# A change to a kernel

A Trainium2 kernel in raw Bass. Each change is traced through the code before it is run; then its result is given, and at the end why.

## The inputs

From the reference program:

~~~python
D_MODEL = 1024
BATCH = 1
SEQ = 128
DEPTH = 2
DEC_BATCH = 1
DEC_SEQ = 1024
PAST_LEN = 128
GRID_W = 64
N_BRANCH = 3
NA_HEADS = 8
NA_HEAD_DIM = 64
NA_WIDTH = NA_HEADS * NA_HEAD_DIM
NA_WIN_ROWS = 8
NA_WIN_COLS = 16
FNET_GROUPS = 4
FNET_GROUP_DIM = 128
FNET_WIDTH = FNET_GROUPS * FNET_GROUP_DIM
DIFF_HEADS = 4
DIFF_QK_DIM = 64
DIFF_V_DIM = 2 * DIFF_QK_DIM
DIFF_WIDTH = DIFF_HEADS * DIFF_V_DIM
BRANCH_WIDTH = 512
IN_WIDTH = 4 * NA_WIDTH + 2 * FNET_WIDTH + 4 * DIFF_WIDTH + N_BRANCH * D_MODEL
ROPE_BASE = 10000.0
EPS = 1e-6
Q_BLOCK = 128
NEG_INF = -1e30
kernel_name = "hybrid_diffusion_na_fnet_diffattn_step"
F32 = jnp.float32
_drawn_inputs = setup_inputs
def setup_inputs(seed: int = 0) -> dict:
    key = jax.random.key(seed)
    ks = jax.random.split(key, 24)
    n = jax.random.normal
    D = D_MODEL
    return {
        "x_prompt": n(ks[0], (BATCH, SEQ, D), F32),
        "x_sample": n(ks[1], (DEC_BATCH, DEC_SEQ, D), F32),
        "cache_na_k": n(ks[2], (DEC_BATCH, DEPTH, NA_HEADS, PAST_LEN, NA_HEAD_DIM), F32),
        "cache_na_v": n(ks[3], (DEC_BATCH, DEPTH, NA_HEADS, PAST_LEN, NA_HEAD_DIM), F32),
        "cache_diff_k": n(ks[4], (DEC_BATCH, DEPTH, DIFF_HEADS, PAST_LEN, 2 * DIFF_QK_DIM), F32),
        "cache_diff_v": n(ks[5], (DEC_BATCH, DEPTH, DIFF_HEADS, PAST_LEN, DIFF_V_DIM), F32),
        "c": n(ks[6], (DEC_BATCH, D), F32),
        "c_ctx": n(ks[7], (D,), F32),
        "norm_g": 1.0 + 0.02 * n(ks[8], (DEPTH, D), F32),
        "w_mod": 0.5 * D ** -0.5 * n(ks[9], (DEPTH, D, 3 * D), F32),
        "b_mod": 0.01 * n(ks[10], (DEPTH, 3 * D), F32),
        "w_in": D ** -0.5 * n(ks[11], (DEPTH, D, IN_WIDTH), F32),
        "na_rpb": 0.1 * n(ks[12], (DEPTH, NA_HEADS, 2 * NA_WIN_ROWS - 1, 2 * NA_WIN_COLS - 1), F32),
        "fnet_w": FNET_WIDTH ** -0.5 * n(ks[13], (DEPTH, FNET_WIDTH, FNET_WIDTH), F32),
        "diff_lq1": 0.1 * n(ks[14], (DEPTH, DIFF_QK_DIM), F32),
        "diff_lk1": 0.1 * n(ks[15], (DEPTH, DIFF_QK_DIM), F32),
        "diff_lq2": 0.1 * n(ks[16], (DEPTH, DIFF_QK_DIM), F32),
        "diff_lk2": 0.1 * n(ks[17], (DEPTH, DIFF_QK_DIM), F32),
        "diff_subln_g": 1.0 + 0.02 * n(ks[18], (DEPTH, DIFF_V_DIM), F32),
        "w_branch": BRANCH_WIDTH ** -0.5 * n(ks[19], (DEPTH, N_BRANCH, BRANCH_WIDTH, D), F32),
        "w_out": D ** -0.5 * n(ks[20], (DEPTH, D, D), F32),
        "final_g": 1.0 + 0.02 * n(ks[21], (D,), F32),
    }
def setup_inputs(seed=0):
    import zlib
    import numpy as np
    out = dict(_drawn_inputs(seed))
    spreads = {}
    factors = {'cache_na_k': 6.031,
     'cache_na_v': 5.075,
     'cache_diff_k': 4.796,
     'cache_diff_v': 4.496,
     'norm_g': 2.93,
     'b_mod': 4.14,
     'na_rpb': 39.32,
     'diff_lq1': 4.379,
     'diff_lk1': 5.297,
     'diff_lq2': 4.386,
     'diff_lk2': 6.101,
     'diff_subln_g': 8.0,
     'final_g': 7.519}
    for name, (base, spread) in spreads.items():
        noise = np.random.default_rng([zlib.crc32(name.encode()), seed]).standard_normal(out[name].shape)
        drawn = base * np.exp(spread * noise) if base else spread * noise
        out[name] = jnp.asarray(drawn.astype(out[name].dtype))
    for name, factor in factors.items():
        out[name] = (out[name] * factor).astype(out[name].dtype)
    return out
~~~

## The kernel

This version passes the check below. Parts that the changes do not touch are left out, as marked.

~~~python
import math
from collections import namedtuple
import numpy as np
import concourse.bass as bass
from concourse import mybir
F32 = mybir.dt.float32
F32R = mybir.dt.float32r
ALU = mybir.AluOpType
ACT = mybir.ActivationFunctionType
AX = mybir.AxisListType
P = 128
DEPTH = 2
D = 1024
KT = D // P
TL = 1024
TC = 128
T = TL + TC
# ... lines 18 to 21 left out
PAST = 128
# ... lines 23 to 25 left out
HEADS = 4
BW = 512
BK = BW // P
# ... lines 29 to 37 stand in the diff
                out += [("u", l, ph, g) for g in range(HEADS)]
                out += [(r, l, ph, m) for m in range(HEADS) for r in "zw"]
                continue
            for p in range(HEADS):
# ... lines 42 to 51 stand in the diff
CHUNK = {c: i for i, c in enumerate(STREAM)}
SPLIT = [c for c in STREAM if c[0] != "m"]
SPLIT_NO = {c: i for i, c in enumerate(SPLIT)}
JOBS = [c for c in SPLIT if c[0] != "g"]
JOB_NO = {c: i for i, c in enumerate(JOBS)}
def chunk_k(c):
    return BK if c[0] in "wb" else KT
# ... lines 59 to 70 left out
def na_tiles(t):
    if t == LT:
        return [(0, P, LT)]
    lo, n, _ = window(t)
    nk = n * GW
    tiles = [(P * j, P * j + P, lo // 2 + j) for j in range(4)] + [(nk, nk + PAST, TILES)]
    return tiles + ([(512, nk, lo // 2 + 4)] if nk > 512 else [])
def build(nc, x_prompt, x_sample, cache_na_k, cache_na_v, cache_diff_k, cache_diff_v, cvec, norm_g, w_mod,
          b_mod, w_in, rpb, fnet_w, lams, subln_g, w_branch, w_out, final_g, na_mask, rope, dft_c, dft_x, dft_t,
          y_prompt, y_sample, new_na_k, new_na_v, new_diff_k, new_diff_v, xs_dram, outs_dram, gates_dram):
    base = (nc.sbuf_base + 31) // 32 * 32
    TB = T * 4
    class Place:
        def __init__(self, at):
            self.at = at
        def __call__(self, name, shape, dtype=F32):
            size = int(np.prod(shape[1:])) * 4
            t = nc.alloc_sbuf_tensor_at(name, shape, dtype, offset=self.at)
            self.at += (size + 31) // 32 * 32
            return t
    keep = Place(base)
    hhi = keep("hhi", [P, KT, T], F32R)
    hlo = keep("hlo", [P, KT, T], F32R)
    wraw = keep("wraw", [P, 2, KT, P])
# ... lines 95 to 99 left out
    csil = keep("csil", [P, KT, 2])
# ... lines 101 to 113 left out
    TK = T + PAST
    pl = Place(y0)
    ysum = pl("ysum", [P, KT, T])
    assert pl.at == arena0
# ... lines 118 to 120 left out
    rstd = pl("rstd", [P, T])
    tn = pl("tn", [P, 2, T])
# ... lines 123 to 128 stand in the diff
    kkl = pl("kkl", [P, 2, TK], F32R)
    vhi = pl("vhi", [P, TILES + 1, P], F32R)
    vlo = pl("vlo", [P, TILES + 1, P], F32R)
# ... lines 132 to 135 left out
    gst = pl("gst", [P, T])
# ... lines 137 to 140 left out
    xi = pl("xi", [P, TK])
    xh = pl("xh", [P, TK], F32R)
    xl = pl("xl", [P, TK], F32R)
# ... lines 144 to 150 left out
    pl = Place(na_at)
# ... lines 152 to 155 left out
    cosT = pl("cosT", [P, TL])
    sinT = pl("sinT", [P, TL])
    assert pl.at <= nc.sbuf_usable_end, pl.at - nc.sbuf_usable_end
    pl = Place(na_at)
    xi_d = pl("xi_d", [P, TK])
    xh_d = pl("xh_d", [P, TK], F32R)
    xl_d = pl("xl_d", [P, TK], F32R)
# ... lines 163 to 170 stand in the diff
    fth = pl("fth", [P, T])
    fzs = pl("fzs", [P, T])
# ... lines 173 to 190 left out
    pl = Place(arena0 + KT * TB)
    pl.at += 3 * TB
    oraw = pl("oraw", [P, 2, T])
    gth = pl("gth", [P, 3, T])
    assert pl.at <= nc.sbuf_usable_end, pl.at - nc.sbuf_usable_end
    xold = nc.alloc_sbuf_tensor_at("xold", [P, 2, T], F32, offset=arena0 + KT * TB + 3 * TB)
    pl = Place(y0)
    fg = pl("fg", [P, D])
    yb = pl("yb", [P, 2, D])
    junk = pl("junk", [P, D])
    fss = pl("fss", [P, 2, 4])
    pl = Place(y0)
    lamraw = nc.alloc_sbuf_tensor_at("lamraw", [P, DEPTH, 4, 64], F32, offset=base)
    lammul = nc.alloc_sbuf_tensor_at("lammul", [P, DEPTH, 2, 64], F32, offset=base + DEPTH * 4 * 64 * 4)
    ps = nc.alloc_psum_tensor("ps", [P, 8, 512], F32)
    flat = ps[:].rearrange("p b n -> p (b n)")
    def group(g):
# ... lines 208 to 214 stand in the diff
        na_s na_b na_e na_r na_p na_pt na_pth na_ptc na_pv na_o df_s df_m df_e df_p df_pt df_pth df_ptc df_pv df_o
        f_store u_pair pair_copied folded x_done q_done q_copied f_hi f_lo f_ctx
        sqo_ready sso_done sso_read rso_ready out_ready o_load0 o_load1 o_hi o_lo g_load0 g_load1 g_load2 y_added
# ... lines 218 to 223 stand in the diff
        barriers[eng] = barriers.get(eng, 0) + 1
        eng.drain().then_inc(S.bar, 1)
        eng.wait_ge(S.bar, 5 * barriers[eng])
    evacs = {"act": S.act_evac, "dve": S.dve_evac}
# ... lines 228 to 245 left out
    def loaded_no(n):
        return w_load[n % 2], 16 * (n // 2 + 1)
    with nc.Block() as block:
        @block.sync
        def _(sp):
            issued = [0]
            def weights_to(n_end):
                while issued[0] < min(n_end, len(STREAM)):
                    n = issued[0]
                    if n >= 2:
                        before = STREAM[n - 2]
                        if before[0] == "m":
                            sp.wait_ge(S.mod_used, before[1] * MODS + before[3] + 1)
                        else:
                            sp.wait_ge(S.w_lo, SPLIT_NO[before] + 1)
                    c = STREAM[n]
                    src = weight(*c).rearrange("(k p) n -> p k n", p=P)
                    sp.dma_start(wraw[:, n % 2, 0:chunk_k(c), :], src).then_inc(w_load[n % 2], 16)
                    issued[0] += 1
            def weight(kind, l, ph, i):
                def cols(w, m):
# ... lines 267 to 280 left out
            def place(n, h, lo, l, ph, p):
                sp.wait_ge(S.x_split, 2 * n + 1)
                for e in range(2):
                    for r, x in enumerate((h, lo)):
                        sp.dma_start(qq[64 * r:64 * r + 64, e, :].bitcast(F32),
                                     x[64 * e:64 * e + 64, 0:T].bitcast(F32)).then_inc(S.q_placed, 16)
                weights_to(CHUNK["v", l, ph, p] + 3)
                sp.wait_ge(S.x_split, 2 * n + 2)
# ... lines 289 to 292 left out
                                         x[64 * e:64 * e + 64, :].bitcast(F32)).then_inc(S.k_placed, 16)
                weights_to(CHUNK["z", l, ph, p] + 3)
# ... lines 295 to 301 stand in the diff
                    sp.wait_ge(S.g_store, 16 * (n + 1))
            for out, src in ((craw[:], cvec), (gcol[:], norm_g), (bcol[:], b_mod), (subg[:], subln_g)):
                sp.dma_start(out, src).then_inc(S.setup_load, 16)
            sp.dma_start(lamraw[:], lams.rearrange("(o a) b c -> o a b c", o=1).broadcast_to([P, DEPTH, 4, 64])
# ... lines 306 to 312 stand in the diff
                weights_to(CHUNK["q", l, "na", 0] + 2)
                sp.wait_ge(S.store, 16 * (l + 1))
# ... lines 315 to 354 left out
                sp.dma_start(cosT[:], rope[0]).then_inc(S.rope_load, 16)
                sp.dma_start(sinT[:], rope[1]).then_inc(S.rope_load, 16)
                for h in range(HEADS):
# ... lines 358 to 371 left out
                    gate_stores(l, "df", h)
# ... lines 373 to 378 left out
                def gate_load(i):
                    n = l * 3 * KT + i
# ... lines 381 to 395 stand in the diff
                        sp.wait_ge(S.o_lo, 3 * BK * (l + 1))
                        for m in range(2):
                            sp.dma_start(xold[:, m, :], xs_dram[m]).then_inc(x_load[m], 16)
                for m in range(KT):
                    weights_to(CHUNK["o", l, "", m] + 3)
# ... lines 401 to 412 left out
        def _(pe):
            mm = nc.tensor.matmul
            def job(c, mhi, mlo, rows_ready=None, between={}):
                s, j, kt = SPLIT_NO[c], JOB_NO[c], chunk_k(c)
                pe.wait_ge(S.w_lo, s + 1)
                if j >= 2:
                    pe.wait_ge(*evacuated(*JOBS[j - 2]))
                for k in range(kt):
                    if rows_ready is not None:
                        pe.wait_ge(rows_ready[0], rows_ready[1] + k + 1)
                    for a, b in ((whi, mhi), (whi, mlo), (wlo, mhi)):
                        for n in range(NC):
                            x = mm(ps[:, 3 * (j % 2) + n, 0:CH], a[:, s % 2, k, :], b[:, k, n * CH:(n + 1) * CH],
                                   start=(k == 0 and a is whi and b is mhi), stop=(k == kt - 1 and a is wlo))
                    if k == kt - 1:
                        x.then_inc(S.w_used, 1)
                    for step in between.get(k, ()):
                        step()
            def filler(l, ph, p, i, bank, k0=0, k1=KT):
                g, n = divmod(i, NC)
                c = ("g", l, "", FILL * (p + (HEADS if ph == "df" else 0)) + g)
                s, at = SPLIT_NO[c], 3 * (l * 3 * KT + c[3]) + n
                if n == 0 and k0 == 0:
                    pe.wait_ge(S.w_lo, s + 1)
                if at and k0 == 0:
                    pe.wait_ge(S.fil_evac, at)
# ... lines 439 to 442 left out
                if k1 == KT:
                    x.then_inc(S.w_used if n == NC - 1 else S.fil_done, 1)
# ... lines 445 to 448 left out
            def cached_keys(n):
                pe.wait_ge(S.kv_load, 32 * (n + 1))
                transposed(6, [ck[:]]).then_inc(S.ck_done, 1)
            def new_keys(n, x):
                pe.wait_ge(S.ck_used, n + 1)
                pe.wait_ge(S.x_split, 2 * n + 2)
                transposed(6, [x[:, TL + PAST:]]).then_inc(S.kc_done, 1)
# ... lines 456 to 464 left out
            def gate_job(n, l, ph, p, x, vt):
                def batch(i):
                    return lambda: values_to_rows(n, l, ph, p, vt, i)
                job(("z", l, ph, p), hhi, hlo,
                    between={1: (lambda: new_keys(n, x),), 2: (batch(0),), 3: (batch(1),), 5: (batch(2),)})
            def score(out, e, t, k0, k1):
                q = qq[:, e, t * P:(t + 1) * P]
                mm(out, q, kkh[:, e, k0:k1], start=True, stop=False)
                return mm(out, q, kkl[:, e, k0:k1], start=False, stop=True)
            pe.wait_ge(S.setup_done, 1)
            pe.wait_ge(S.xtok_ready, 32)
            for g in range(2 * TILES):
                t, half = divmod(g, 2)
                if g >= 2:
                    pe.wait_ge(S.xtok_used, g - 1)
# ... lines 480 to 489 stand in the diff
            for i in range(MODS):
                modulation(0, i)
            barrier(pe)
            for l in range(DEPTH):
                pe.wait_ge(S.sq_added, (KT - 1) * (l + 1))
                for n in range(NC):
                    x = mm(ps[:, n, 0:CH], ones[:], sqs[:, n * CH:(n + 1) * CH], start=True, stop=True)
                x.then_inc(S.ss_done, 1)
                for p in range(HEADS):
                    n, u = 2 * HEADS * l + p, l * HEADS + p
                    u0, b0 = u * 2 * TILES, u * NA_BATCHES
                    if p:
                        pe.wait_ge(S.na_b, u0)
                        pe.wait_ge(S.fil_evac, 3 * (l * 3 * KT + FILL * p))
# ... lines 504 to 544 left out
                    pe.wait_ge(S.q_placed, 64 * (n + 1))
# ... lines 546 to 549 left out
                    pe.wait_ge(*evacuated("z", l, "na", p))
                    scores(0, 1)
                    pe.wait_ge(S.v_lo, 3 * n + 3)
                    for t in range(TILES):
# ... lines 554 to 557 left out
                        probs_t(t, 1)
                        if t:
# ... lines 560 to 567 stand in the diff
                        pe.wait_ge(S.q_done, 2 * n)
                        pe.wait_ge(S.f_ctx, n)
                    if g + 1 < HEADS:
                        job(("u", l, "fn", g + 1), hhi, hlo)
# ... lines 572 to 619 left out
                for h in range(HEADS):
                    n, u = 2 * HEADS * l + HEADS + h, l * HEADS + h
                    n9, g0, o0 = u * TILES, u * (3 * LT + 1), u * 5
                    if h:
                        pe.wait_ge(S.df_e, 2 * n9)
                        pe.wait_ge(S.fil_evac, 3 * (l * 3 * KT + FILL * (HEADS + h)))
                    job(("q", l, "df", h), hhi, hlo)
                    if h:
                        values(u - 1, 4, FILL * (HEADS + h) * 3)
                    cached_keys(n)
                    job(("k", l, "df", h), hhi, hlo)
                    if h:
                        pe.wait_ge(S.ck_used, n + 1)
                        square_sums(u - 1, (0, 1))
                    job(("v", l, "df", h), hhi, hlo)
# ... lines 635 to 641 stand in the diff
                        if t == LT:
                            x = score(ps[:, 3 * m, 0:P], m, t, TL + PAST, TK)
# ... lines 644 to 659 left out
                    pe.wait_ge(S.q_placed, 64 * (n + 1))
# ... lines 661 to 665 left out
                    pe.wait_ge(*evacuated("z", l, "df", h))
# ... lines 667 to 670 left out
                    for t in range(1, TILES):
# ... lines 672 to 682 left out
                        else:
                            filler(l, "df", h, t, 7, 0, 1)
                            probs_t(t - 1, 1)
                            filler(l, "df", h, t, 7, 1, KT)
# ... lines 687 to 689 left out
                            values(u, t // 2 - 1, 3 * FILL * (HEADS + h) + t + 1)
                    probs_t(LT, 0)
# ... lines 692 to 702 stand in the diff
            for t in range(TILES):
                if t >= 2:
# ... lines 705 to 709 left out
        def _(act):
            fn = nc.scalar.activation
            split = [0]
            def split_to(s_end):
                while split[0] < min(s_end, len(SPLIT)):
                    s = split[0]
                    n, kt = CHUNK[SPLIT[s]], chunk_k(SPLIT[s])
                    act.wait_ge(*loaded_no(n))
                    if s >= 2:
                        act.wait_ge(S.w_used, s - 1)
                    fn(whi[:, s % 2, 0:kt, :], wraw[:, n % 2, 0:kt, :], ACT.Copy).then_inc(S.w_hi, 1)
                    split[0] += 1
            def projected(*c):
                split_to(SPLIT_NO[c] + 2)
                act.wait_ge(S.w_used, SPLIT_NO[c] + 1)
                return group(JOB_NO[c] % 2)
            def filled(l, ph, p, i, bank):
                g, n = divmod(i, NC)
                c = ("g", l, "", FILL * (p + (HEADS if ph == "df" else 0)) + g)
                at = l * 3 * KT + c[3]
                if n == 0:
                    split_to(SPLIT_NO[c] + 2)
                    if at:
                        act.wait_ge(S.g_store, 16 * at)
                    act.wait_ge(*evacuated("z", l, ph, p))
                if n == NC - 1:
                    act.wait_ge(S.w_used, SPLIT_NO[c] + 1)
                else:
                    act.wait_ge(S.fil_done, (NC - 1) * at + n + 1)
                fn(gst[:, n * CH:(n + 1) * CH], ps[:, bank, 0:CH], ACT.Tanh, scale=0.5).then_inc(S.fil_evac, 1)
            def keys_out(g, outs):
                for out in outs:
                    fn(by_chunk(out[:, 0:2 * CH]), g[:, 0:2], ACT.Copy)
                    fn(out[:, 2 * CH:TL], g[:, 2, 0:TL - 2 * CH], ACT.Copy)
                    x = fn(out[:, TL + PAST:], g[:, 2, TL - 2 * CH:], ACT.Copy)
                return x
            def cached_keys(n, outs):
                act.wait_ge(S.ck_done, n + 1)
                for out in outs:
                    x = fn(out[:, TL:TL + PAST], ps[:, 6, 0:P], ACT.Copy)
                x.then_inc(S.ck_used, 1)
            def gate_tanh(l, ph, p):
                g = projected("z", l, ph, p)
                at = l * 3 * KT + FILL * (p + (HEADS if ph == "df" else 0))
                if at:
                    act.wait_ge(S.g_store, 16 * at)
                fn(by_chunk(gst[:]), g, ACT.Tanh, scale=0.5).then_inc(S.th_ready, 1)
                split_to(SPLIT_NO["z", l, ph, p] + 3)
# ... lines 758 to 763 stand in the diff
                act.wait_ge(S.kc_done, n + 1)
                if n:
                    act.wait_ge(S.k_store, 32 * n)
                fn(kout[:], ps[:, 6, 0:P], ACT.Copy).then_inc(S.kc_used, 1)
                for i, (bank, a, b) in enumerate(((7, 0, 4), (6, 4, 8), (7, 8, 9))):
                    act.wait_ge(S.v_done, 3 * n + i + 1)
                    src = ps[:, bank, 0:(b - a) * P].rearrange("p (t n) -> p t n", n=P)
                    if i == 2:
                        fn(vout[:], ps[:, bank, 0:P], ACT.Copy).then_inc(S.v_out, 1)
                    fn(vhi[:, a:b, :], src, ACT.Copy).then_inc(S.v_hi, 1)
# ... lines 774 to 780 left out
            act.wait_ge(S.setup_load, 16 * 5)
# ... lines 782 to 784 left out
            act.wait_ge(S.xtok_used, 2 * TILES)
# ... lines 786 to 789 left out
            for l in range(DEPTH):
# ... lines 791 to 794 left out
                act.wait_ge(S.mod_ready, l + 1)
# ... lines 796 to 800 left out
                for p in range(HEADS):
# ... lines 802 to 806 left out
                    fn(by_chunk(xh[:, 0:T]), g, ACT.Copy, scale=0.125).then_inc(S.act_evac, 1)
                    g = projected("k", l, "na", p)
                    act.wait_ge(S.x_split, 2 * n + 1)
                    act.wait_ge(S.q_placed, 64 * (n + 1))
                    cached_keys(n, (xi, xh))
                    keys_out(g, (xi, xh)).then_inc(S.act_evac, 1)
# ... lines 813 to 831 left out
                    for t in range(TILES):
                        highs(t, 0)
                        if t + 1 < TILES:
                            exps(t + 1, 0)
                        highs(t, 1)
                        if t + 1 < TILES:
                            exps(t + 1, 1)
                        filled(l, "na", p, t, 2)
                    split_to(SPLIT_NO["g", l, "", FILL * p + FILL - 1] + 3)
                barrier(act)
                for g in range(HEADS):
                    n = l * HEADS + g
                    for gg in ((0, 1) if g == 0 else (g + 1,) if g + 1 < HEADS else ()):
                        fn(by_chunk(uT[:, gg % 2, :]), projected("u", l, "fn", gg), ACT.Copy).then_inc(S.act_evac, 1)
                    for j in range(4):
                        act.wait_ge(S.u_pair, 5 * n + j + 1)
                        fn(xcs[:, j].rearrange("p a b -> p (a b)"), ps[:, 6 + j % 2, 0:256], ACT.Copy
                           ).then_inc(S.pair_copied, 1)
                    for i in range(2):
# ... lines 851 to 854 left out
                        fn(qsb[:, i, 0:w], ps[:, 3 * (g % 2) + 1 if i == 0 else 6, 0:w], ACT.Copy).then_inc(S.q_copied, 1)
# ... lines 856 to 858 left out
                    fn(ft[:, TL:], ps[:, 7, 0:P], ACT.Copy).then_inc(S.f_ctx, 1)
                    act.drain()
                    act.wait_ge(S.q_done, 2 * n + 2)
                    fn(fhi[:, g, :], ft[:], ACT.Copy).then_inc(S.f_hi, 1)
# ... lines 863 to 869 left out
                def head_norm(n, chunks):
                    for c in chunks:
                        act.wait_ge(S.sso_done, NC * n + c + 1)
                        fn(rso[:, c * CH:(c + 1) * CH], ps[:, 6 + c % 2, 0:CH], ACT.Ln, bias=eps[:, 0:1],
                           scale=1.0 / P).then_inc(S.sso_read, 1)
                    if c == NC - 1:
                        act.drain()
# ... lines 877 to 882 stand in the diff
                    n9, g0 = u * TILES, u * (3 * LT + 1)
                    g = projected("q", l, "df", h)
                    fn(by_chunk(xi_d[:, 0:T]), g, ACT.Copy, scale=0.125).then_inc(S.act_evac, 1)
                    if h:
                        head_squares(u - 1)
# ... lines 888 to 901 stand in the diff
                    rows(n, l, "df", h)
                    gate_tanh(l, "df", h)
                    def exps(t, m):
                        nk = TC if t == LT else TL + PAST
# ... lines 906 to 911 left out
                    def highs(t, g):
# ... lines 913 to 918 left out
                        fn(aTh[:, 3 * g:3 * g + w, (t % 2) * P:(t % 2 + 1) * P],
                           ps[:, 6, 0:w * P].rearrange("p (t n) -> p t n", n=P), ACT.Copy).then_inc(S.df_pth, 1)
# ... lines 921 to 925 left out
                    for t in range(1, TILES):
# ... lines 927 to 930 left out
                        if t % 2:
                            highs(t - 1, 2)
                            exps(t + 1, 1)
                            filled(l, "df", h, t, 7)
                        else:
                            filled(l, "df", h, t, 7)
                            highs(t - 1, 2)
                            if t + 1 < TILES:
                                exps(t + 1, 1)
                    highs(LT, 0)
                    split_to(SPLIT_NO["g", l, "", FILL * (HEADS + h) + FILL - 1] + 3)
# ... lines 942 to 957 stand in the diff
                for m in range(KT):
                    split_to(SPLIT_NO["o", l, "", m] + 2)
                    if l + 1 < DEPTH:
                        act.wait_ge(*evacuated("o", l, "", m))
                        squares(l + 1, m)
                split_to(SPLIT_NO["o", l, "", KT - 1] + 3)
# ... lines 964 to 975 left out
        def _(dve):
            v = nc.vector
            ths = [0]
            dve.wait_ge(S.setup_load, 16 * 5)
# ... lines 980 to 983 left out
            v.tensor_reduce(lprod[:], lammul[:], AX.X, ALU.add).then_inc(S.lprod_ready, 1)
# ... lines 985 to 988 left out
            v.tensor_scalar(csil[:], cth[:], 0.5, None, ALU.mult).then_inc(S.csil_ready, 1)
# ... lines 990 to 993 left out
            for g in range(2 * TILES):
                t, half = divmod(g, 2)
                dve.wait_ge(S.xtok_done, g + 1)
                v.tensor_copy(xT[:, 4 * half:4 * half + 4, t * P:(t + 1) * P],
                              ps[:, g % 2, :].rearrange("p (k n) -> p k n", k=4)).then_inc(S.xtok_used, 1)
            barrier(dve)
            for l in range(DEPTH):
                dve.wait_ge(S.mod_used, (l + 1) * MODS)
# ... lines 1002 to 1007 left out
                v.tensor_scalar(mul_g[:], modr[:, 2 * KT:, :], 0.25, None, ALU.mult).then_inc(S.mod_ready, 1)
# ... lines 1009 to 1027 left out
                def silu_gate(g, tanh, out):
                    ths[0] += 1
                    dve.wait_ge(S.th_ready, ths[0])
                    v.scalar_tensor_tensor(out=by_chunk(out[:]), in0=by_chunk(tanh[:]), scalar=1.0, in1=g,
                                           op0=ALU.add, op1=ALU.mult).then_inc(S.dve_evac, 1)
# ... lines 1033 to 1038 left out
                for p in range(HEADS):
# ... lines 1040 to 1042 left out
                    def biased(t, e):
# ... lines 1044 to 1048 left out
                        if t == LT:
# ... lines 1050 to 1052 left out
                            v.tensor_scalar(st[:, 2:3], st[:, 0:1], -1.0, None, ALU.mult).then_inc(S.na_b, 1)
                            return
                        _, m, at = window(t)
# ... lines 1056 to 1107 left out
                for g in range(HEADS):
# ... lines 1109 to 1122 left out
                    for i in range(2):
# ... lines 1124 to 1128 left out
                        v.tensor_tensor(ft[:, TL - 2 * first - i:TL // 2:-2], ps[:, bank, first:HK],
                                        qsb[:, i, first:HK], ALU.add).then_inc(S.q_done, 1)
                for m in range(HEADS):
                    silu_gate(group(JOB_NO["z", l, "fn", m] % 2), fth, fzs)
                    dve.drain()
                    dve.wait_ge(S.w_used, SPLIT_NO["w", l, "fn", m] + 1)
# ... lines 1135 to 1139 left out
                def head_out(u):
                    dve.wait_ge(S.rso_ready, u + 1)
                    v.scalar_tensor_tensor(out=obuf[:], in0=obuf[:], scalar=subg[:, l:l + 1], in1=rso[:],
                                           op0=ALU.mult, op1=ALU.mult)
                    dve.drain()
                    v.tensor_tensor(obuf[:], obuf[:], zs[:], ALU.mult).then_inc(S.out_ready, 1)
                dve.wait_ge(S.rope_load, 32 * (l + 1))
                for h in range(HEADS):
# ... lines 1148 to 1160 stand in the diff
                    def maxes(t, m):
                        nk = TC if t == LT else TL + PAST
# ... lines 1163 to 1165 left out
                    def scaled_e2(t):
                        st = stat[:, t % 2]
                        nk = TC if t == LT else TL + PAST
# ... lines 1169 to 1173 left out
                    def combined(t):
# ... lines 1175 to 1177 left out
                        v.scalar_tensor_tensor(out=e1[:, t % 3, 0:nk], in0=e1[:, t % 3, 0:nk], scalar=st[:, 4:5],
                                               in1=e2[:, t % 2, 0:nk], op0=ALU.mult, op1=ALU.add).then_inc(S.df_p, 1)
                    def lows(t, g):
# ... lines 1181 to 1184 left out
                        at = (slice(None), slice(3 * g, 3 * g + w), slice((t % 2) * P, (t % 2 + 1) * P))
                        v.tensor_tensor(aTl[at], ps[:, 6, 0:w * P].rearrange("p (t n) -> p t n", n=P),
                                        aTh[at].bitcast(F32), ALU.subtract).then_inc(S.df_ptc, 1)
# ... lines 1188 to 1218 left out
                            out_pair(t // 2 - 1)
                    lows(LT, 0)
# ... lines 1221 to 1230 stand in the diff
                                    ).then_inc(S.y_lo, 1)
                for i in range(3 * KT):
                    b, m = divmod(i, KT)
                    n = l * 3 * KT + i
                    dve.wait_ge(g_load[n % 3], 16 * (n // 3 + 1))
                    dve.wait_ge(S.w_used, SPLIT_NO["b", l, "", i] + 1)
                    out = ysum[:, m, :] if b == 0 else gth[:, i % 3, :]
# ... lines 1238 to 1243 stand in the diff
                y_low(KT - 1)
                for m in range(KT):
                    n = l * KT + m
                    dve.wait_ge(S.w_used, SPLIT_NO["o", l, "", m] + 1)
                    dve.wait_ge(x_load[m % 2], 16 * (n // 2 + 1))
                    g = group(JOB_NO["o", l, "", m] % 2)
                    for src, lo, hi, j in ((g[:, 0:2], 0, 2 * CH, 0), (g[:, 2, 0:TL - 2 * CH], 2 * CH, TL, 0),
                                           (g[:, 2, TL - 2 * CH:], TL, T, 1)):
# ... lines 1252 to 1267 left out
        def _(pool):
            g_ = nc.gpsimd
            split = [0]
            def split_to(s_end):
                while split[0] < min(s_end, len(SPLIT)):
                    s = split[0]
                    n, kt = CHUNK[SPLIT[s]], chunk_k(SPLIT[s])
                    pool.wait_ge(S.w_hi, s + 1)
                    g_.tensor_tensor(wlo[:, s % 2, 0:kt, :], wraw[:, n % 2, 0:kt, :],
                                     whi[:, s % 2, 0:kt, :].bitcast(F32), ALU.subtract).then_inc(S.w_lo, 1)
                    split[0] += 1
            def add_squares(i):
                for m in range(1, KT):
# ... lines 1281 to 1283 left out
                    g_.tensor_tensor(sqs[:], sqs[:], sq[:, m % 2, :], ALU.add).then_inc(S.sq_added, 1)
# ... lines 1285 to 1287 left out
            g_.affine_select(out=ident[:], in_=ident[:], compare_op=ALU.not_equal, fill=1.0, base=0,
                             pattern=[[-1, P]], channel_multiplier=1).then_inc(S.setup_done, 1)
# ... lines 1290 to 1293 left out
            for l in range(DEPTH):
                for ph in ("na", "fn", "df"):
                    for p in range(HEADS):
                        n = 2 * HEADS * l + (HEADS if ph == "df" else 0) + p
                        if ph == "fn":
                            split_to(SPLIT_NO["u", l, ph, 0] + min(p, 2) + 3)
                            pool.wait_ge(S.f_hi, l * HEADS + p + 1)
# ... lines 1301 to 1308 stand in the diff
                            else:
                                pool.wait_ge(S.xh_ready, 2 * (l * HEADS + p) + r + 1)
                            w = (T, TK)[r]
                            if r:
                                pool.wait_ge(S.q_placed, 64 * (n + 1))
                            g_.tensor_tensor(x2[:, 0:w], x0[:, 0:w], x1[:, 0:w].bitcast(F32), ALU.subtract
                                             ).then_inc(S.x_split, 1)
                        if ph == "na":
                            u = l * HEADS + p
                            pool.wait_ge(S.mask_load, 16 * (l + 1))
                            pool.wait_ge(S.bias_load, 128 * (u + 1))
# ... lines 1320 to 1329 stand in the diff
                    if ph == "fn":
                        split_to(SPLIT_NO["w", l, ph, HEADS - 1] + 3)
                    barrier(pool)
                for i in range(3 * KT):
                    split_to(SPLIT_NO["b", l, "", i] + 2)
                    if i >= KT:
                        pool.wait_ge(*evacuated("b", l, "", i))
                        g_.tensor_tensor(ysum[:, i % KT, :], ysum[:, i % KT, :], gth[:, i % 3, :], ALU.add
# ... lines 1338 to 1374 left out
def kernel(x_prompt, x_sample, cache_na_k, cache_na_v, cache_diff_k, cache_diff_v, c, c_ctx, norm_g, w_mod, b_mod,
# ... lines 1376 to 1400 left out
    args = [nc.dram_tensor(n, a.shape, F32, kind="ExternalInput").ap() for n, a in ins.items()]
    args += [nc.dram_tensor(n, s, F32, kind="ExternalOutput").ap() for n, s in outs.items()]
    args.append(nc.dram_tensor("xs_dram", (KT, P, T), F32, kind="Internal").ap())
    args.append(nc.dram_tensor("outs_dram", (3, BK, P, T), F32, kind="Internal").ap())
    args.append(nc.dram_tensor("gates_dram", (3 * KT, P, T), F32, kind="Internal").ap())
# ... lines 1406 to 1408 left out
~~~

## The check

Each version is built for the chip and then run in the instruction-level simulator with its race detector on. The run must end, and the outputs must be finite and agree with the reference within bounds. A version can fail by a data race, a semaphore race, a deadlock, NaN or inf, wrong values, a read of memory that it has not written, or a refusal by the build. The simulator fills memory that was never written with NaN and refuses most reads of bytes that still belong to an earlier tile.

## Change 1, to the kernel above

~~~diff
--- before.py
+++ after.py
@@ -29,9 +29,11 @@
 EPS = 1e-6
 MODS = 3 * KT
 ROUTE = {"z": "dve", "q": "act", "k": "act", "v": "act", "u": "act", "w": "dve", "b": "dve", "o": "dve"}
+MOD_AHEAD = 6
+MOD_GROUP = 4
 FILL = 3
 def plan():
-    out = [("m", 0, "", i) for i in range(MODS)]
+    out = []
     for l in range(DEPTH):
         for ph in ("na", "fn", "df"):
             if ph == "fn":
@@ -42,10 +44,12 @@
                 out += [(r, l, ph, p) for r in "qkvz"]
                 at = FILL * (p + (HEADS if ph == "df" else 0))
                 out += [("g", l, "", at + i) for i in range(FILL)]
+        if l + 1 < DEPTH:
+            out += [("m", l + 1, "", i) for i in range(MOD_AHEAD)]
         for i in range(3 * KT):
             out.append(("b", l, "", i))
-            if l + 1 < DEPTH:
-                out.append(("m", l + 1, "", i))
+            if l + 1 < DEPTH and i + MOD_AHEAD < MODS:
+                out.append(("m", l + 1, "", i + MOD_AHEAD))
         out += [("o", l, "", m) for m in range(KT)]
     return out
 STREAM = plan()
@@ -123,6 +127,7 @@
     assert pl.at <= nc.sbuf_usable_end
     pl = Place(y0)
     xtok = pl("xtok", [P, TILES, D])
+    wmod0 = nc.alloc_sbuf_tensor_at("wmod0", [P, 4, KT, MOD_GROUP * P], F32, offset=base)
     pl = Place(y0)
     qq = pl("qq", [P, 2, T], F32R)
     kkh = pl("kkh", [P, 2, TK], F32R)
@@ -163,8 +168,9 @@
     xr = pl("xr", [P, TK])
     xc = pl("xc", [P, TK])
     vT_d = pl("vT_d", [P, T])
-    sqo = nc.alloc_sbuf_tensor_at("sqo", [P, T], F32, offset=pl.at)
-    rso = nc.alloc_sbuf_tensor_at("rso", [P, T], F32, offset=pl.at + TB)
+    xk_d = nc.alloc_sbuf_tensor_at("xk_d", [P, TK], F32, offset=pl.at)
+    rso = nc.alloc_sbuf_tensor_at("rso", [P, T], F32, offset=pl.at + TK * 4)
+    sqo = gst
     HK = TL // 4
     pl = Place(y0)
     uT = pl("uT", [P, 2, T])
@@ -208,7 +214,7 @@
         return ps[:, 3 * g:3 * g + NC, 0:CH]
     def by_chunk(ap):
         return ap.rearrange("p (c n) -> p c n", n=CH)
-    names = """bar setup_load setup_done xtok_ready xtok_used w_load0 w_load1 w_hi w_lo w_used mod_used mod_ready
+    names = """bar setup_load m_load0 m_load1 m_load2 m_load3 setup_done xtok_ready xtok_used w_load0 w_load1 w_hi w_lo w_used mod_used mod_ready
         sq_ready sq_added ss_done rstd_ready csil_ready cth_ready lprod_ready xtok_done t_ready hi_ready h_ready act_evac dve_evac th_ready masked kv_load mask_load bias_load tab_load rope_load fg_load v_out xh_ready
         ck_done ck_used kc_done kc_used v_done v_hi v_lo vc_hi vc_lo x_split xs_copied q_placed k_placed
         rope_done store k_store o_store fil_done fil_evac g_store
@@ -218,6 +224,7 @@
         x_load0 x_load1 y_hi y_lo fin_tr fin_rs fin_y fin_st0 fin_st1""".split()
     S = namedtuple("Semaphores", names)(*[nc.alloc_semaphore(n) for n in names])
     w_load, o_load, x_load = (S.w_load0, S.w_load1), (S.o_load0, S.o_load1), (S.x_load0, S.x_load1)
+    m_load = (S.m_load0, S.m_load1, S.m_load2, S.m_load3)
     g_load = (S.g_load0, S.g_load1, S.g_load2)
     barriers = {}
     def barrier(eng):
@@ -295,7 +302,7 @@
             def gate_stores(l, ph, p):
                 first = FILL * (p + (HEADS if ph == "df" else 0))
                 for i in range(first, first + FILL):
-                    weights_to(CHUNK["g", l, "", i] + 4)
+                    weights_to(min(CHUNK["g", l, "", i] + 4, CHUNK["g", l, "", 3 * KT - 1] + 3))
                     n = l * 3 * KT + i
                     sp.wait_ge(S.fil_evac, 3 * (n + 1))
                     sp.dma_start(gates_dram[i], gst[:]).then_inc(S.g_store, 16)
@@ -306,7 +313,13 @@
                          ).then_inc(S.setup_load, 16)
             sp.dma_start(xtok[:, 0:LT, :], x_sample[0].rearrange("(t p) d -> p t d", p=P)).then_inc(S.xtok_ready, 16)
             sp.dma_start(xtok[:, LT, :], x_prompt[0]).then_inc(S.xtok_ready, 16)
-            weights_to(MODS + 2)
+            for g in range(MODS // MOD_GROUP):
+                if g >= 4:
+                    sp.wait_ge(S.mod_used, MOD_GROUP * (g - 3))
+                cols = slice(g * MOD_GROUP * P, (g + 1) * MOD_GROUP * P)
+                sp.dma_start(wmod0[:, g % 4], w_mod[0, :, cols].rearrange("(k p) n -> p k n", p=P)
+                             ).then_inc(m_load[g % 4], 16)
+            weights_to(2)
             barrier(sp)
             for l in range(DEPTH):
                 sp.dma_start(xs_dram.rearrange("k p t -> p k t"), xT[:]).then_inc(S.store, 16)
@@ -381,15 +394,18 @@
                     if i >= 3:
                         sp.wait_ge(*gate_used(l, i - 3))
                     sp.dma_start(gth[:, i % 3, :], gates_dram[i]).then_inc(g_load[n % 3], 16)
-                for i in range(3 * BK):
-                    n = l * 3 * BK + i
+                def out_load(i):
                     if i >= 2:
-                        sp.wait_ge(S.o_lo, n - 1)
+                        sp.wait_ge(S.o_lo, l * 3 * BK + i - 1)
                     sp.dma_start(oraw[:, i % 2, :], outs_dram[i // BK, i % BK]).then_inc(o_load[i % 2], 16)
-                    if i % BK == BK - 1:
-                        gate_load(i // BK)
+                for i in range(BK):
+                    out_load(i)
+                for i in range(3):
+                    gate_load(i)
                 for i in range(3 * KT):
                     weights_to(CHUNK["b", l, "", i] + 4)
+                    if i < 2 * BK:
+                        out_load(BK + i)
                     if 1 <= i < 3 * KT - 2:
                         gate_load(i + 2)
                     if i == 2 * KT:
@@ -480,10 +496,16 @@
                 transposed(g % 2, [xtok[:, t, (4 * half + j) * P:(4 * half + j + 1) * P] for j in range(4)]
                            ).then_inc(S.xtok_done, 1)
             def modulation(l, i):
-                n = CHUNK["m", l, "", i]
-                pe.wait_ge(*loaded_no(n))
+                if l:
+                    n = CHUNK["m", l, "", i]
+                    pe.wait_ge(*loaded_no(n))
+                    w = wraw[:, n % 2]
+                else:
+                    g, j = divmod(i, MOD_GROUP)
+                    pe.wait_ge(m_load[g % 4], 16 * (g // 4 + 1))
+                    w = wmod0[:, g % 4, :, j * P:(j + 1) * P]
                 for k in range(KT):
-                    x = mm(ps[:, 7, 2 * i:2 * i + 2], wraw[:, n % 2, k, :], csil[:, k, :],
+                    x = mm(ps[:, 7, 2 * i:2 * i + 2], w[:, k, :], csil[:, k, :],
                            start=(k == 0), stop=(k == KT - 1))
                 x.then_inc(S.mod_used, 1)
             pe.wait_ge(S.csil_ready, 1)
@@ -560,8 +582,8 @@
                             filler(l, "na", p, t, 2)
                         values(t)
                 barrier(pe)
+                job(("u", l, "fn", 0), hhi, hlo)
                 pe.wait_ge(S.tab_load, 48 * (l + 1))
-                job(("u", l, "fn", 0), hhi, hlo)
                 for g in range(HEADS):
                     n = l * HEADS + g
                     if g >= 1:
@@ -635,7 +657,7 @@
                     if h:
                         square_sums(u - 1, (2,))
                         pe.wait_ge(S.sso_read, NC * u)
-                    gate_job(n, l, "df", h, xi_d, vT_d)
+                    gate_job(n, l, "df", h, xk_d, vT_d)
                     def scores(t, m):
                         if t >= 1:
                             pe.wait_ge(S.df_e, 2 * (n9 + t - 1) + m + 1)
@@ -692,11 +714,14 @@
                 values((l + 1) * HEADS - 1, 4, 3 * FILL * 2 * HEADS)
                 square_sums((l + 1) * HEADS - 1, (0, 1, 2))
                 barrier(pe)
+                if l + 1 < DEPTH:
+                    for i in range(MOD_AHEAD):
+                        modulation(l + 1, i)
                 for i in range(3 * KT):
                     b = i // KT
                     job(("b", l, "", i), omh[b], oml[b], (S.o_lo, 3 * BK * l + b * BK) if i % KT == 0 else None)
-                    if l + 1 < DEPTH:
-                        modulation(l + 1, i)
+                    if l + 1 < DEPTH and i + MOD_AHEAD < MODS:
+                        modulation(l + 1, i + MOD_AHEAD)
                 for m in range(KT):
                     job(("o", l, "", m), hhi, hlo, (S.y_lo, KT * l) if m == 0 else None)
                 barrier(pe)
@@ -758,6 +783,7 @@
             def values_out(l, ph, p, vt):
                 g = projected("v", l, ph, p)
                 fn(by_chunk(vt[:]), g, ACT.Copy).then_inc(S.act_evac, 1)
+                split_to(SPLIT_NO["v", l, ph, p] + 3)
             def rows(n, l, ph, p):
                 act.wait_ge(S.kv_load, 32 * (n + 1))
                 fn(vhi[:, TILES, :], vraw[:], ACT.Copy).then_inc(S.vc_hi, 1)
@@ -877,6 +903,7 @@
                         fn(rso[:], rso[:], ACT.Exp, scale=-0.5).then_inc(S.rso_ready, 1)
                 def head_squares(u):
                     act.wait_ge(S.df_o, 5 * (u + 1))
+                    act.wait_ge(S.g_store, 16 * (l * 3 * KT + FILL * (HEADS + u % HEADS + 1)))
                     fn(sqo[:], obuf[:], ACT.Square).then_inc(S.sqo_ready, 1)
                 for h in range(HEADS):
                     n, u = 2 * HEADS * l + HEADS + h, l * HEADS + h
@@ -888,14 +915,17 @@
                     act.wait_ge(S.rope_done, 2 * u + 1)
                     fn(xh_d[:, 0:T], xi_d[:, 0:T], ACT.Copy).then_inc(S.xh_ready, 1)
                     g = projected("k", l, "df", h)
-                    act.wait_ge(S.x_split, 2 * n + 1)
-                    act.wait_ge(S.q_placed, 64 * (n + 1))
-                    cached_keys(n, (xi_d,))
-                    keys_out(g, (xi_d,)).then_inc(S.act_evac, 1)
+                    if h:
+                        act.wait_ge(S.kc_done, n)
+                        act.wait_ge(S.x_split, 2 * n)
+                    cached_keys(n, (xk_d,))
+                    keys_out(g, (xk_d,)).then_inc(S.act_evac, 1)
                     if h:
                         head_norm(u - 1, (0, 1))
                     act.wait_ge(S.rope_done, 2 * u + 2)
-                    fn(xh_d[:], xi_d[:], ACT.Copy).then_inc(S.xh_ready, 1)
+                    act.wait_ge(S.q_placed, 64 * (n + 1))
+                    act.wait_ge(S.x_split, 2 * n + 1)
+                    fn(xh_d[:], xk_d[:], ACT.Copy).then_inc(S.xh_ready, 1)
                     values_out(l, "df", h, vT_d)
                     if h:
                         head_norm(u - 1, (2,))
@@ -942,16 +972,20 @@
                 head_squares((l + 1) * HEADS - 1)
                 head_norm((l + 1) * HEADS - 1, (0, 1, 2))
                 barrier(act)
-                for i in range(3 * BK):
+                def out_high(i):
                     n = l * 3 * BK + i
                     act.wait_ge(o_load[i % 2], 16 * (n // 2 + 1))
                     fn(omh[i // BK][:, i % BK, :], oraw[:, i % 2, :], ACT.Copy).then_inc(S.o_hi, 1)
+                for i in range(BK):
+                    out_high(i)
                 def y_high(m):
                     act.wait_ge(S.y_added, l * 2 * KT + KT + m + 1)
                     act.wait_ge(S.w_used, SPLIT_NO["b", l, "", 2 * KT - 1] + 1)
                     fn(hhi[:, m, :], ysum[:, m, :], ACT.Copy).then_inc(S.y_hi, 1)
                 for i in range(3 * KT):
                     split_to(SPLIT_NO["b", l, "", i] + 2)
+                    if i < 2 * BK:
+                        out_high(BK + i)
                     if i > 2 * KT:
                         y_high(i - 2 * KT - 1)
                 y_high(KT - 1)
@@ -1148,13 +1182,14 @@
                     n, u = 2 * HEADS * l + HEADS + h, l * HEADS + h
                     n9 = u * TILES
                     for r in range(2):
+                        x = (xi_d, xk_d)[r]
                         dve.wait_ge(*evacuated("qk"[r], l, "df", h))
-                        v.stream_shuffle(xr[:, 0:TL], xi_d[:, 0:TL], [(i + 16) % 32 for i in range(32)])
+                        v.stream_shuffle(xr[:, 0:TL], x[:, 0:TL], [(i + 16) % 32 for i in range(32)])
                         dve.drain()
                         v.tensor_tensor(xr[:, 0:TL], xr[:, 0:TL], sinT[:], ALU.mult)
-                        v.tensor_tensor(xc[:, 0:TL], xi_d[:, 0:TL], cosT[:], ALU.mult)
+                        v.tensor_tensor(xc[:, 0:TL], x[:, 0:TL], cosT[:], ALU.mult)
                         dve.drain()
-                        v.tensor_tensor(xi_d[:, 0:TL], xc[:, 0:TL], xr[:, 0:TL], ALU.add).then_inc(S.rope_done, 1)
+                        v.tensor_tensor(x[:, 0:TL], xc[:, 0:TL], xr[:, 0:TL], ALU.add).then_inc(S.rope_done, 1)
                     if h:
                         head_out(u - 1)
                     value_lows(n)
@@ -1221,10 +1256,12 @@
                     out_pair(4)
                 head_out((l + 1) * HEADS - 1)
                 barrier(dve)
-                for i in range(3 * BK):
+                def out_low(i):
                     dve.wait_ge(S.o_hi, l * 3 * BK + i + 1)
                     v.tensor_tensor(oml[i // BK][:, i % BK, :], oraw[:, i % 2, :],
                                     omh[i // BK][:, i % BK, :].bitcast(F32), ALU.subtract).then_inc(S.o_lo, 1)
+                for i in range(BK):
+                    out_low(i)
                 def y_low(m):
                     dve.wait_ge(S.y_hi, l * KT + m + 1)
                     v.tensor_tensor(hlo[:, m, :], ysum[:, m, :], hhi[:, m, :].bitcast(F32), ALU.subtract
@@ -1238,6 +1275,8 @@
                     v.scalar_tensor_tensor(out=by_chunk(out), in0=by_chunk(gth[:, i % 3, :]), scalar=1.0,
                                            in1=group(JOB_NO["b", l, "", i] % 2), op0=ALU.add, op1=ALU.mult
                                            ).then_inc(S.dve_evac, 1)
+                    if i < 2 * BK:
+                        out_low(BK + i)
                     if i >= 2 * KT + 2:
                         y_low(i - 2 * KT - 2)
                 y_low(KT - 2)
@@ -1301,8 +1340,8 @@
                             g_.tensor_tensor(flo[:, p, :], ft[:], fhi[:, p, :].bitcast(F32), ALU.subtract
                                              ).then_inc(S.f_lo, 1)
                             continue
-                        x0, x1, x2 = (xi, xh, xl) if ph == "na" else (xi_d, xh_d, xl_d)
                         for r in range(2):
+                            x0, x1, x2 = (xi, xh, xl) if ph == "na" else ((xi_d, xk_d)[r], xh_d, xl_d)
                             split_to(SPLIT_NO["kv"[r], l, ph, p] + 2)
                             if ph == "na":
                                 pool.wait_ge(*evacuated("qk"[r], l, ph, p))
@@ -1320,10 +1359,10 @@
                             for e in range(2):
                                 x = g_.tensor_tensor(bias[:, e], bias[:, e], mask[:], ALU.add)
                             x.then_inc(S.masked, 1)
-                        split_to(SPLIT_NO["z", l, ph, p] + 2)
                         pool.wait_ge(S.vc_hi, n + 1)
                         g_.tensor_tensor(vlo[:, TILES, :], vraw[:], vhi[:, TILES, :].bitcast(F32), ALU.subtract
                                          ).then_inc(S.vc_lo, 1)
+                        split_to(SPLIT_NO["z", l, ph, p] + 2)
                         for i in range(FILL):
                             split_to(SPLIT_NO["g", l, "", FILL * (p + (HEADS if ph == "df" else 0)) + i] + 2)
                         split_to(SPLIT_NO["g", l, "", FILL * (p + (HEADS if ph == "df" else 0)) + FILL - 1] + 3)
~~~

### Trace

1. Hunks in diff order.
 - `plan`: layer 0's modulation chunks leave STREAM; layer 1's first six "m" chunks come before ("b",0,"",0), the rest interleave with "b".
 - `wmod0`: [P,4,8,512] F32 at `base`.
 - `sqo`/`rso`: `xk_d` takes sqo's place, `rso` moves up, `sqo = gst`.
 - Semaphores m_load0..3 are added.
 - `gate_stores`: prefetch is capped at the last "g" chunk + 3.
 - SP setup: six wmod0 loads replace `weights_to(MODS + 2)`.
 - SP branch phase: `out_load` is split, four before and eight inside the "b" loop.
 - PE: `modulation` source; the tab_load wait moves below a job; gate_job takes `xk_d`; six modulations run ahead.
 - ACT: extra split_to in values_out; g_store wait in head_squares; the key path moves to xk_d; out_high is split.
 - DVE: rope takes xi_d or xk_d; out_low is split.
 - Pool: x0 is chosen per r; one split_to moves.

2. Where does wmod0 lie? KT = 8 and MOD_GROUP*P = 512, so one slot is 8*512*4 = 16384 bytes per partition and four are 65536. It spans base to base+65536. `hhi` and `hlo` are 8*1152*4 = 36864 bytes each, 73728 together from `base`, so wmod0 stays within them. They receive h data only after the setup barrier.

3. What else lies at `base` during setup? `lamraw` is allocated at `offset=base`: 2*4*64*4 = 2048 bytes. `lammul` is at `base + DEPTH * 4 * 64 * 4`: 2*2*64*4 = 1024 bytes from base+2048. Both lie inside wmod0 slot 0 (bytes 0 to 16383), on all 128 partitions.

4. Does anything order these accesses? SP issues `sp.dma_start(lamraw[:], ...)` with an increment of setup_load, then the two xtok loads, then g = 0: `sp.dma_start(wmod0[:, g % 4], ...)`. The only wait in the loop is under `if g >= 4`, so g = 0 has none. DMA writes to lamraw and wmod0[:,0] are both in flight. The Trainium skill (DMA page) says two DMAs through one engine are not ordered in their writes, and that the ordering available is the completion semaphore. No wait on setup_load stands between them on SP.

5. Could the DVE side still be ordered? DVE does `dve.wait_ge(S.setup_load, 16 * 5)`, and its lambda work reads lamraw and writes lammul; `v.tensor_reduce(lprod[:], lammul[:], ...)` reads lammul, then raises lprod_ready. The lammul product itself is left out, but the printed reduce alone reads bytes that the wmod0 DMA writes. SP waits for no lprod_ready before g = 0, and the reduce follows setup_load, which says nothing of m_load0. The suspicion holds: unordered writes by two DMAs, and an unordered DMA write against a DVE read.

6. Later groups: g = 4 waits mod_used >= 4 and reuses slot 0 after modulations 0..3; g = 5 waits 8 and reuses slot 1. PE waits m_load[g%4] >= 16 for g < 4, and 32 for g = 4, 5. These counts close. The operand `w[:, k, :]` is 128 F32 columns in SBUF, as wraw's was.

7. Does the stream still advance at the end of layer 0's df phase? Let L be the chunk number of the last "g" chunk. L+1..L+6 are m0..m5 and b0 is L+7. SP's cap `CHUNK[..., 3 * KT - 1] + 3` issues at most chunk L+2 (m1) before its barrier; L+3 would need mod_used for m0.

8. What do ACT and Pool ask for there? SPLIT omits "m", so the entry after the last "g" is b0. For h = 3, `filled` at i = 6 calls `split_to(SPLIT_NO[c] + 2)`, which includes b0. ACT then executes `act.wait_ge(*loaded_no(n))` with n = L+7. Chunk L+7 is issued only after chunks L+3 onwards, each waiting on mod_used for m0 and its successors, which PE raises after `barrier(pe)`. That barrier needs ACT, and `S.bar` wants all five engines. This is a cycle in layer 0: ACT waits for the b0 load, SP and PE cannot pass the barrier. In the earlier plan b0 was L+1, within the prefetch. So a hang also exists, far later than setup.

9. sqo on gst: head_squares for unit u waits g_store 16*(24l + 3*(4 + u%4 + 1)), the last store of that head's three gate rows. The next gst writer is gate_tanh, whose `projected("z", ...)` waits w_used of z. PE issues square_sums(u-1) before that z job and matmuls complete in order, so the reads are finished. This closes.

10. xk_d: ACT writes it after `kc_done >= n` and `x_split >= 2*n` for h > 0, which cover the previous head's new_keys read and Pool's r = 1 subtract. xh_d's second write waits q_placed and x_split 2n+1, so Pool's read of xh_d for q is done. Rope writes `x[:, 0:TL]` after the qk evacuation; cached_keys writes columns TL onwards. These close. rso ends 512 bytes higher (5120 - 4608); the total cannot be formed from the printed lines.

11. out_load/out_high/out_low: load i waits o_lo >= l*12 + i - 1, meaning i-2 was consumed. Iterations 0..7 bring in 4..11; PE's job at i = 8 needs o_lo for rows 4..7 and DVE emits low 4 after job 0. Nothing circular appears here.

12. Ranking: the overlap of wmod0 slot 0 with lamraw and lammul is met in setup, on every schedule, since no semaphore orders the pair. The hang over b0 is also certain but comes only at layer 0's last diff head. The forecast is a data race in setup, with the hang waiting behind it.

Verdict before the run: it fails with a data race (chance of passing: 2 in 100).

### Result

The version failed with a data race.

~~~text
RaceCondition: Single-core race (core 0)
WRITE(wmod0_76) without proper synchronization with prior op WRITE(lamraw_141) that updates setup_load to 80, but this WRITE only waited on setup_load >= 0. Both are SDMA packets (numbered per (queue, engine) ring, over the whole run, in the order their producers registered them): prior is packets on HWDGE queue of SP (qSPDynamicHW) engines 0,1,2,3,4,5,6,7,8,9,10,11,12,13,14,15 (#4 on engine 0); current is packets on HWDGE queue of SP (qSPDynamicHW) engines 0,1,2,3,4,5,6,7,8,9,10,11,12,13,14,15 (#7 on engine 0): same ring (engine 0), but no packet from #4 up to (not including) #7 carries DMB o [cut]
Prior Instruction I-150 :  SP DMACopy out=[dt.float32@lamraw_141_set:[[512, 128], [1, 512]]] in=[dt.float32@lams_set:[[0, 128], [1, 512]]] queue=qSPDynamicHW mode=Copy oob_is_err=True cce_op=AluOpType.bypass single_packet=False ant_dge_precooked=True  update:S[setup_load]+=16
Current Instruction I-153 :  SP DMACopy out=[dt.float32@wmod0_76_set:[[16384, 128], [512, 8], [1, 512]]] in=[dt.float32@w_mod_set:[[3072, 128], [393216, 8], [1, 512]]] queue=qSPDynamicHW mode=Copy oob_is_err=True cce_op=AluOpType.bypass single_packet=False ant_dge_precooked=True  update:S[m_load0]+=16
~~~

## Trying a fix

Steps 3 to 5 found this: I-153 fills `wmod0` from `base` over `lamraw` from I-150, having waited for `setup_load` >= 0, not 80; the message is cut. Bytes past `lammul` avoid every overlap without a wait. Step 8's hang needs its cure too: ACT and Pool must stop before `b` 0.

~~~diff
--- before.py
+++ after.py
@@ -128,5 +128,5 @@
     pl = Place(y0)
     xtok = pl("xtok", [P, TILES, D])
-    wmod0 = nc.alloc_sbuf_tensor_at("wmod0", [P, 4, KT, MOD_GROUP * P], F32, offset=base)
+    wmod0 = nc.alloc_sbuf_tensor_at("wmod0", [P, 4, KT, MOD_GROUP * P], F32, offset=base + DEPTH * 6 * 64 * 4)
     pl = Place(y0)
     qq = pl("qq", [P, 2, T], F32R)
@@ -754,5 +754,5 @@
                 at = l * 3 * KT + c[3]
                 if n == 0:
-                    split_to(SPLIT_NO[c] + 2)
+                    split_to(min(SPLIT_NO[c] + 2, SPLIT_NO["b", l, "", 0]))
                     if at:
                         act.wait_ge(S.g_store, 16 * at)
@@ -969,5 +969,5 @@
                                 exps(t + 1, 1)
                     highs(LT, 0)
-                    split_to(SPLIT_NO["g", l, "", FILL * (HEADS + h) + FILL - 1] + 3)
+                    split_to(min(SPLIT_NO["g", l, "", FILL * (HEADS + h) + FILL - 1] + 3, SPLIT_NO["b", l, "", 0]))
                 head_squares((l + 1) * HEADS - 1)
                 head_norm((l + 1) * HEADS - 1, (0, 1, 2))
@@ -1365,6 +1365,8 @@
                         split_to(SPLIT_NO["z", l, ph, p] + 2)
                         for i in range(FILL):
-                            split_to(SPLIT_NO["g", l, "", FILL * (p + (HEADS if ph == "df" else 0)) + i] + 2)
-                        split_to(SPLIT_NO["g", l, "", FILL * (p + (HEADS if ph == "df" else 0)) + FILL - 1] + 3)
+                            split_to(min(SPLIT_NO["g", l, "", FILL * (p + (HEADS if ph == "df" else 0)) + i] + 2,
+                                         SPLIT_NO["b", l, "", 0]))
+                        split_to(min(SPLIT_NO["g", l, "", FILL * (p + (HEADS if ph == "df" else 0)) + FILL - 1] + 3,
+                                     SPLIT_NO["b", l, "", 0]))
                     if ph == "fn":
                         split_to(SPLIT_NO["w", l, ph, HEADS - 1] + 3)
~~~

`lamraw` and `lammul` end at `base` + 3072; `wmod0` now spans 3072 to 68608, inside the 73728 bytes of `hhi` and `hlo`. ACT and Pool reach the barrier without the `b` 0 load, then request `b` 0 and `b` 1 in their own loops, after PE can free the six modulation slots. The remaining risk is a hidden user of `hlo` during setup or an unprinted wait in the rewritten difference branch; the printed counts close, so a pass is likelier. Chance of passing: 77 in 100.

The patched version passed the check.

The run confirms that moving `wmod0` and capping the splits suffice together; neither was tested alone, and the patched version was not run on a chip. The patch cures the fault. "avoid every overlap" is too wide: `wmod0` still shares bytes with `hhi` and `hlo`, which step 2 places after the setup barrier. The try's "six modulation slots" are six chunks that pass through the two slots of `wraw`. The patch gives up splitting `b` 0 and `b` 1 before the barrier, in layer 1 too, where no modulation chunk intervenes.

## Why change 1 failed

The deciding rule: within one ring, with no barrier bit (the message names DMB) between them and no wait for the earlier DMA's completion, a later packet's write is not ordered after an earlier packet's write. The Trainium skill's DMA page gives the completion semaphore as the order to rely on. Before the change, the setup weight loads went to `wraw`, which `keep` places after `hhi` and `hlo`, clear of `lamraw`.

A second rule governs the hang of step 8: an engine may not demand, before a barrier, a chunk whose issue needs another engine to pass that barrier. Before the change, `b` 0 directly followed the last "g" chunk, within SP's prefetch.

A chip may be harmed by the overlap: nothing orders the landing of the two writes, and DVE's `lammul` reads can meet weight bytes, giving wrong lambdas. Not run on a chip.

The trace in hindsight. The forecast was right, by the right cause. Steps 2 to 4 decided it, and the message names that pair of writes. Step 5's `lammul` read follows from the printed `tensor_reduce`; the message does not reach it.

Step 8's hang over b0 was not shown by a run of its own: the race ended the failing version's run first. The printed lines support it, and the patched version does not have it, because the splits on ACT and Pool stop before b0 until the barrier is passed. SP's printed `weights_to` in the "b" loop then issues the remaining modulation chunks.

Step 10 left rso's space total open because lines are left out; the patched version built and passed with that placement.

To carry over. When a change places a new buffer at a fixed offset, list every other tensor allocated over those bytes, and check that waits or a barrier order the buffer's accesses against theirs, unless both only read. Where chunks move within a prefetch stream, check that no engine demands, before a barrier, a chunk that is issued only after it.
